# A change to a kernel

A Trainium2 kernel in raw Bass. Each change is traced through the code before it is run; then its result is given, and at the end why.

## The inputs

From the reference program:

~~~python
D_MODEL = 1024
BATCH = 1
SEQ = 512
DEPTH = 1
D_MIX = D_MODEL
D_POOL = D_MIX // 2
POOL_WINDOWS = (2, 4, 8, 16)
N_POOL_GROUPS = len(POOL_WINDOWS)
POOL_GROUP = D_POOL // N_POOL_GROUPS
D_GMLP = D_MIX - D_POOL
N_GMLP_HEADS = 8
GMLP_HEAD = D_GMLP // N_GMLP_HEADS
CHUNK = 128
D_FF = 2816
N_SUB = 3
N_MOD = 3
EPS = 1e-6
HALF_STEP = 0.5
kernel_name = "hybrid_pool_gmlp_macaron_adaln"
_drawn_inputs = setup_inputs
def setup_inputs(seed: int = 0) -> dict:
    key = jax.random.key(seed)
    ks = jax.random.split(key, 24)
    f32 = jnp.float32
    L, D = DEPTH, D_MODEL
    def nrm(k, shape, fan_in):
        return jax.random.normal(k, shape, f32) * (fan_in ** -0.5)
    def gain(k, shape):
        return 1.0 + 0.05 * jax.random.normal(k, shape, f32)
    return {
        "x": jax.random.normal(ks[0], (BATCH, SEQ, D), f32),
        "c": jax.random.normal(ks[1], (BATCH, D), f32),
        "w_ada": nrm(ks[2], (L, D, N_SUB * N_MOD * D), D),
        "b_ada": 0.02 * jax.random.normal(ks[3], (L, N_SUB * N_MOD * D), f32),
        "norm_ffn1_g": gain(ks[4], (L, D)),
        "ffn1_w_in": nrm(ks[5], (L, D, 2 * D_FF), D),
        "ffn1_w_out": nrm(ks[6], (L, D_FF, D), D_FF),
        "norm_mix_g": gain(ks[7], (L, D)),
        "w_mix_in": nrm(ks[8], (L, D, D_POOL + 2 * D_GMLP), D),
        "w_pool": nrm(ks[9], (L, N_POOL_GROUPS, POOL_GROUP, POOL_GROUP), POOL_GROUP),
        "pool_scale": gain(ks[10], (L, D_POOL)),
        "gmlp_ln_g": gain(ks[11], (L, D_GMLP)),
        "gmlp_ln_b": 0.02 * jax.random.normal(ks[12], (L, D_GMLP), f32),
        "w_spatial": nrm(ks[13], (L, N_GMLP_HEADS, CHUNK, CHUNK), CHUNK),
        "b_spatial": gain(ks[14], (L, N_GMLP_HEADS, CHUNK)),
        "w_mix_out": nrm(ks[15], (L, D_MIX, D), D_MIX),
        "norm_ffn2_g": gain(ks[16], (L, D)),
        "ffn2_w_in": nrm(ks[17], (L, D, 2 * D_FF), D),
        "ffn2_w_out": nrm(ks[18], (L, D_FF, D), D_FF),
        "norm_final_g": gain(ks[19], (D,)),
    }
def setup_inputs(seed=0):
    import zlib
    import numpy as np
    out = dict(_drawn_inputs(seed))
    spreads = {}
    factors = {'norm_ffn1_g': 2.728,
     'pool_scale': 2.871,
     'gmlp_ln_g': 4.97,
     'gmlp_ln_b': 27.477,
     'b_spatial': 3.495,
     'norm_ffn2_g': 3.579}
    for name, (base, spread) in spreads.items():
        noise = np.random.default_rng([zlib.crc32(name.encode()), seed]).standard_normal(out[name].shape)
        drawn = base * np.exp(spread * noise) if base else spread * noise
        out[name] = __import__('jax').numpy.asarray(drawn.astype(out[name].dtype))
    for name, factor in factors.items():
        out[name] = (out[name] * factor).astype(out[name].dtype)
    return out
~~~

## The kernel

This version passes the check below. Parts that the changes do not touch are left out, as marked.

~~~python
from contextlib import ExitStack
import concourse.bass as bass
from concourse import mybir
P = 128
F32 = mybir.dt.float32
F32R = mybir.dt.float32r
ALU = mybir.AluOpType
ACT = mybir.ActivationFunctionType
EPS = 1e-6
HALF_STEP = 0.5
POOL_WINDOWS = (2, 4, 8, 16)
PAD = max(POOL_WINDOWS)
def build_program(nc, x, c, w_ada, b_ada, norm_ffn1_g, ffn1_w_in, ffn1_w_out, norm_mix_g, w_mix_in,
                  w_pool, pool_scale, gmlp_ln_g, gmlp_ln_b, w_spatial, b_spatial, w_mix_out,
                  norm_ffn2_g, ffn2_w_in, ffn2_w_out, norm_final_g, out):
    T, D = x.shape[1], x.shape[2]
    F = ffn1_w_out.shape[1]
    HEADS = w_spatial.shape[1]
    HC = D // 2 // HEADS
    KD, KF, KH = D // P, F // P, D // 2 // P
    NT = T // P
    NMOD = w_ada.shape[2] // P
    TILES = 2 * KD
    KC = KF // 2
    FULL, HALF = TILES * P, KC * P
    UP1 = 0
    DOWN1 = UP1 + KF
    MIXIN = DOWN1 + 2 * KD
    MIXOUT = MIXIN + 2 + KD // 2
    UP2 = MIXOUT + KD // 2
    DOWN2 = UP2 + KF
    END = DOWN2 + 2 * KD
    assert T == 512 and KF % 2 == 0 and D == 1024 and HEADS * HC == D // 2 and HC == 64
    FIRST = 2 * KD
    UNIT = 2 * P
    UNITS = (NMOD - FIRST) // 2
    assert KF < UNITS <= KF + KD and (UNITS - KF) % 2 == 0
    KA = KD // 2
    LAG = 2
    KV = 5
# ... lines 41 to 45 left out
    NV = at
    ctx = ExitStack()
    with ctx:
        def sb(name, shape, dt=F32, scope=ctx):
            return scope.enter_context(nc.sbuf_tensor(name, shape, dt))
        def sem(name):
            return ctx.enter_context(nc.semaphore(name))
        xT = sb("xT", [P, KD, T])
        w_raw = sb("w_raw", [P, 2, FULL])
        w_hi = sb("w_hi", [P, 2, FULL], F32R)
        w_lo = sb("w_lo", [P, 2, FULL], F32R)
        ada_raw = sb("ada_raw", [P, 2, KA, UNIT])
        ada_acc = sb("ada_acc", [P, 2, UNIT])
        work = sb("work", [P, 3, T])
        ident = sb("ident", [P, P])
        ones = sb("ones", [P, P])
# ... lines 62 to 65 left out
        half_gate = sb("half_gate", [P, 2, KD])
        small = sb("small", [P, 64])
        with ExitStack() as over_h:
            vrow = sb("vrow", [P, P], F32, over_h)
# ... lines 70 to 73 left out
        with ExitStack() as over_a:
            ada_first = sb("ada_first", [P, KD, 2, KD, P], F32, over_a)
            acc_first = sb("acc_first", [P, KD, 2, P], F32, over_a)
            x_tok = sb("x_tok", [P, NT, D], F32, over_a)
        with ExitStack() as over_a:
            y_hi = sb("y_hi", [P, KD, T], F32R, over_a)
# ... lines 80 to 86 left out
            ln_b = sb("ln_b", [P, KH * P], F32, over_a)
            bias_t = sb("bias_t", [P, KH, P], F32, over_a)
            wp = sb("wp", [P, KH, P], F32, over_a)
            ws_raw = sb("ws_raw", [P, HEADS, P], F32, over_a)
            wsT = sb("wsT", [P, HEADS, P], F32, over_a)
        a_hi = sb("a_hi", [P, KF, T], F32R)
        a_lo = sb("a_lo", [P, KF, T], F32R)
        ps = ctx.enter_context(nc.psum_tensor("ps", [P, 8, T], F32))
        SUM, MOD = 6, 7
        MOD_ODD = 5
        mv = small[:, 0:2 * NT].rearrange("p (t s) -> p t s", s=2)
        rstd_in = small[:, 8:8 + NT]
        rstd = small[:, 12:12 + NT]
        minus_half = small[:, 16:16 + NT]
        inv_count = small[:, 20:20 + PAD]
        r_tok = small[:, 36:36 + NT]
        dummy = small[:, 40:41]
        eps_col = small[:, 41:42]
        stats = sb("stats", [P, NT, 6])
        raw_full = [sem("raw_full0"), sem("raw_full1")]
        hi_ready = sem("hi_ready")
        lo_ready = sem("lo_ready")
        chunk_done = sem("chunk_done")
        vec_full = sem("vec_full")
        x_full = sem("x_full")
        ws_full = sem("ws_full")
        first_full = [sem(f"first_full{k}") for k in range(KD)]
        ada_full = [sem("ada_full0"), sem("ada_full1")]
        mix_full = sem("mix_full")
        out_full = sem("out_full")
        consts = sem("consts")
        dve_const = sem("dve_const")
        ws_masked = sem("ws_masked")
        vec_T = sem("vec_T")
        vcol_ready = sem("vcol_ready")
        cact_ready = sem("cact_ready")
        first_step = sem("first_step")
        first_summed = sem("first_summed")
        first_taken = sem("first_taken")
        first_gain = sem("first_gain")
        mod_ready = sem("mod_ready")
        mod_link = sem("mod_link")
        x_T = sem("x_T")
        x_sq = sem("x_sq")
        x_copied = sem("x_copied")
        ws_T = sem("ws_T")
        ws_ready = sem("ws_ready")
        sum_done = sem("sum_done")
        sq_summed = sem("sq_summed")
        root_ready = sem("root_ready")
        diag_ready = sem("diag_ready")
        r_spread = sem("r_spread")
        scaled = sem("scaled")
        h_hi_ready = sem("h_hi_ready")
        h_ready = sem("h_ready")
        silu_ready = sem("silu_ready")
        prod_ready = sem("prod_ready")
        a_hi_ready = sem("a_hi_ready")
        a_ready = sem("a_ready")
        ada_link = sem("ada_link")
        ada_summed = sem("ada_summed")
        x_new = sem("x_new")
        sq_ready = sem("sq_ready")
        sq_added = sem("sq_added")
        v_gelu = sem("v_gelu")
        ln_stat = sem("ln_stat")
        ln_eps = sem("ln_eps")
# ... lines 154 to 175 left out
        def up_w(w):
            return w[0].rearrange("(k p) (s n) -> p k s n", p=P, s=2)
        def down_w(w):
            return w[0].rearrange("(s k p) n -> p s k n", p=P, s=2)
        def kpn(w):
            return w[0].rearrange("(k p) n -> p k n", p=P)
        w_ada_v = kpn(w_ada)
        def pair_view(ring, s):
            return ring[:, s].rearrange("p (s k n) -> p s k n", s=2, n=P)
        def half_view(ring, s):
            return ring[:, s, 0:HALF].rearrange("p (k n) -> p k n", n=P)
        def v_view(ring, s):
            return ring[:, s].rearrange("p (k n) -> p k n", n=KH * P)
        def mod_col(section, k):
            return mod[:, section * KD + k:section * KD + k + 1]
        def vec(name, k):
            return vcol[:, rows[name] + k:rows[name] + k + 1]
        block = ctx.enter_context(nc.Block())
        @block.sync
        def _(sp):
            def raw_free(chunk):
                if not (isinstance(chunk, int) and chunk < 2):
                    sp.wait_ge(lo_ready, chunk - 1)
            def load_pair(w, j, s, chunk):
                raw_free(chunk)
                for g in range(2):
                    sp.dma_start(pair_view(w_raw, s)[:, g], up_w(w)[:, :, g, bass.ds(j * P, P)])\
                      .then_inc(raw_full[s], 16)
            def load_two(w, col, s, chunk):
                raw_free(chunk)
                for g in range(2):
                    sp.dma_start(pair_view(w_raw, s)[:, g], kpn(w)[:, :, col + g * P:col + (g + 1) * P])\
                      .then_inc(raw_full[s], 16)
            def load_v(w, kq, s, chunk):
                raw_free(chunk)
                for g in range(2):
                    k0 = kq * 4 + 2 * g
                    sp.dma_start(v_view(w_raw, s)[:, 2 * g:2 * g + 2],
                                 kpn(w)[:, k0:k0 + 2, 2 * KH * P:3 * KH * P]).then_inc(raw_full[s], 16)
            def load_down(w, m, s, chunk):
                raw_free(chunk)
                for g, (k0, k1) in enumerate(((0, KC // 2), (KC // 2, KC))):
                    sp.dma_start(half_view(w_raw, s)[:, k0:k1], down_w(w)[:, s, k0:k1, bass.ds(m * P, P)])\
                      .then_inc(raw_full[s], 16)
            def load_ada(u):
                for s in range(2):
                    if not (isinstance(u, int) and u == 0):
                        sp.wait_ge(ada_link, u * KD - KA * (1 - s))
                    sp.dma_start(ada_raw[:, s], w_ada_v[:, s * KA:(s + 1) * KA,
                                                        bass.ds(u * UNIT + FIRST * P, UNIT)])\
                      .then_inc(ada_full[s], 16)
            def load_vec(name, v):
                n = v.shape[-1] // P
                sp.dma_start(vrow[rows[name]:rows[name] + n, :], v.rearrange("a (k p) -> (a k) p", p=P))\
                  .then_inc(vec_full, 16)
            def load_first(k):
                for sec in range(2):
                    sp.dma_start(ada_first[:, k, sec], w_ada_v[:, :, (sec * KD + k) * P:(sec * KD + k + 1) * P])\
                      .then_inc(first_full[k], 16)
            def load_x(t):
                sp.dma_start(x_tok[:, t, :], x[0, t * P:(t + 1) * P, :]).then_inc(x_full, 16)
            load_x(0)
            load_vec("c", c)
            load_vec("b_ada", b_ada)
            load_x(1)
            load_vec("g1", norm_ffn1_g)
            load_vec("gmix", norm_mix_g)
            load_x(2)
            load_vec("g2", norm_ffn2_g)
            load_vec("gfin", norm_final_g.rearrange("(a d) -> a d", a=1))
            load_x(3)
            load_vec("pool_scale", pool_scale)
            load_first(0)
            load_pair(ffn1_w_in, 0, 0, 0)
            load_first(1)
            load_pair(ffn1_w_in, 1, 1, 1)
            for k in range(2, KD):
                load_first(k)
            load_ada(0)
            for j in range(2):
                load_pair(ffn1_w_in, j + 2, j, UP1 + j + 2)
                load_ada(j + 1)
            with sp.Fori(1, KF // 2 - 1) as i:
                for s in range(2):
                    load_pair(ffn1_w_in, i * 2 + (s + 2), s, i * 2 + (s + 2 + UP1))
                    load_ada(i * 2 + (s + 1))
            load_ada(KF - 1)
            with sp.Fori(0, (UNITS - KF) // 2) as i:
                for q in range(2):
                    for s in range(2):
# ... lines 266 to 272 left out
            for q in range(2):
                load_two(w_mix_in, q * UNIT, q, MIXIN + 2 + q)
            sp.wait_ge(chunk_done, MIXIN)
            sp.dma_start(ws_raw[:], w_spatial[0].rearrange("h t s -> t h s")).then_inc(ws_full, 16)
            sp.dma_start(wp[:], w_pool[0].rearrange("g c d -> c g d")).then_inc(mix_full, 16)
            sp.dma_start(ln_g[:], gmlp_ln_g.to_broadcast([P, KH * P])).then_inc(mix_full, 16)
            sp.dma_start(ln_b[:], gmlp_ln_b.to_broadcast([P, KH * P])).then_inc(mix_full, 16)
            for h in range(HEADS):
                sp.dma_start(bias_t[(h % 2) * HC:(h % 2 + 1) * HC, h // 2, :],
                             b_spatial[0, h:h + 1, :].to_broadcast([HC, P])).then_inc(mix_full, 16)
            for q in range(2, 4):
                load_two(w_mix_in, q * UNIT, q % 2, MIXIN + 2 + q)
            for q in range(KD // 2):
                load_two(w_mix_out, q * UNIT, q % 2, MIXOUT + q)
            with sp.Fori(0, KF // 2) as i:
                for s in range(2):
                    load_pair(ffn2_w_in, i * 2 + s, s, i * 2 + s + UP2)
            with sp.Fori(0, KD) as m:
                for s in range(2):
                    load_down(ffn2_w_out, m, s, m * 2 + s + DOWN2)
            for t in (0, 1, 2, 3):
                if t == 1:
                    sp.wait_ge(y_out_act, 1)
                else:
                    sp.wait_ge(y_out_dve, max(t, 1))
                sp.dma_start(out[0, t * P:(t + 1) * P, :], out_tok[:, t, :]).then_inc(out_full, 16)
            sp.wait_ge(out_full, 16 * NT)
        @block.gpsimd
        def _(pool):
# ... lines 302 to 319 left out
            for g, w in enumerate(POOL_WINDOWS):
# ... lines 321 to 324 left out
                while d < w:
# ... lines 326 to 333 left out
                    if d < w:
                        ins.then_inc(win_link, 1)
                        link += 1
                        pool.wait_ge(win_link, link)
                    else:
                        ins.then_inc(win_ready, 1)
        @block.scalar
        def _(act):
            def split_hi(s, n, chunk):
                number, half = (chunk, chunk // 2) if isinstance(chunk, int) else chunk
                act.wait_ge(raw_full[s], half * 32 + 32)
                if not (isinstance(number, int) and number < 2):
                    act.wait_ge(chunk_done, number - 1)
                nc.scalar.copy(w_hi[:, s, 0:n], w_raw[:, s, 0:n]).then_inc(hi_ready, 1)
            def h_his(count0, shift_section):
                for k in range(KD):
                    act.wait_ge(scaled, count0 + k + 1)
                    nc.scalar.activation(h_hi[:, k, :], work[:, k % 2, :], ACT.Identity,
                                         bias=mod_col(shift_section, k)).then_inc(h_hi_ready, 1)
            def root(n):
                act.wait_ge(sum_done, n)
                nc.scalar.activation(r_tok, ps[:, SUM if n < 4 else MOD, 0:NT], ACT.Sqrt, bias=eps_col,
                                     scale=1.0 / D).then_inc(root_ready, 1)
            act.wait_ge(dve_const, 2)
            act.wait_ge(vcol_ready, 1)
            nc.scalar.activation(c_act[:], vcol[:, rows["c"]:rows["c"] + KD], ACT.Silu).then_inc(cact_ready, 1)
            for k in range(KD):
                act.wait_ge(x_T, k + 1)
                if k >= 2:
                    act.wait_ge(sq_summed, k - 1)
                nc.scalar.activation(work[:, k % 2, :], ps[:, k % 4, :], ACT.Square).then_inc(x_sq, 1)
            root(1)
            for s in range(2):
                split_hi(s, FULL, s)
            h_his(0, 0)
            def up_step(j, jn, s, n_next, nxt):
                act.wait_ge(chunk_done, nxt[0] - 1)
                if not (isinstance(jn, int) and jn == 0):
                    act.wait_ge(prod_ready, jn)
                nc.scalar.activation(work[:, 0, :], ps[:, 2 * s, :], ACT.Silu).then_inc(silu_ready, 1)
                split_hi(s, n_next, nxt)
                act.wait_ge(prod_ready, jn + 1)
                nc.scalar.copy(a_hi[:, bass.ds(j, 1), :], work[:, 1:2, :]).then_inc(a_hi_ready, 1)
            def up(base, nth):
                for j in range(2):
                    up_step(j, j + nth * KF, j, FULL, (base + j + 2, base // 2 + 1))
                with act.Fori(1, KF // 2 - 1) as i:
                    for s in range(2):
                        up_step(i * 2 + s, i * 2 + (s + nth * KF), s, FULL,
                                (i * 2 + (s + base + 2), i + (base // 2 + 1)))
                for s in range(2):
                    j = KF - 2 + s
                    up_step(j, j + nth * KF, s, HALF, (base + j + 2, (base + j + 2) // 2))
            def square(m, x_count, added):
                act.wait_ge(x_new, x_count + 1)
                act.wait_ge(sq_added, added)
                src = xT[:, m, :] if isinstance(m, int) else xT[:, bass.ds(m, 1), :]
                dst = work[:, 0, :] if isinstance(m, int) else work[:, 0:1, :]
                nc.scalar.activation(dst, src, ACT.Square).then_inc(sq_ready, 1)
            def copy_out(m):
                act.wait_ge(out_T, m + 1)
                src = ps[:, SUM, :].rearrange("p (t f) -> p t f", t=NT)
                nc.scalar.copy(out_tok[:, :, bass.ds(m * P, P)], src).then_inc(out_copied, 1)
            def down(base, x_count, sq_count, last):
                nc.scalar.activation(dummy, ones[:, 0:1], ACT.Sqrt)
                with act.Fori(0, KD - 1) as m:
                    for s in range(2):
                        split_hi(s, HALF, (m * 2 + (base + s + 2), m + (base // 2 + 1)))
                    square(m, m + x_count, m + (sq_count + 1))
                    if last:
                        copy_out(m)
                if not last:
                    split_hi(0, FULL, base + 2 * KD)
                square(KD - 1, x_count + KD - 1, sq_count + KD)
                if last:
                    copy_out(KD - 1)
            up(UP1, 0)
            down(DOWN1, 0, 0, False)
            root(2)
            h_his(KD, 3)
            split_hi(1, FULL, MIXIN + 1)
            split_hi(0, FULL, MIXIN + 2)
            split_hi(1, FULL, MIXIN + 3)
            for t in range(NT):
                act.wait_ge(chunk_done, MIXIN + 2)
                nc.scalar.activation(v_tok[:, t, :], ps[:, t, :], ACT.Gelu_apprx_tanh).then_inc(v_gelu, 1)
            for q in range(2):
                act.wait_ge(ws_T, q + 1)
                nc.scalar.copy(wsT[:, 4 * q:4 * q + 4, :],
                               ps[:, 6 + q, :].rearrange("p (h t) -> p h t", h=4)).then_inc(ws_ready, 1)
            for q in range(2):
                act.wait_ge(chunk_done, MIXIN + 3 + q)
                for g in range(2):
                    nc.scalar.copy(xa[:, 2 * q + g, PAD:PAD + T], ps[:, (4, 5, 0, 1)[2 * q + g], :])\
                        .then_inc(xa_ready, 1)
                split_hi(q, FULL, MIXIN + 4 + q)
            for q in range(2):
                act.wait_ge(chunk_done, MIXIN + 5 + q)
                for g in range(2):
                    nc.scalar.activation(u_gelu[:, 2 * q + g, :], ps[:, (2, 3, 4, 5)[2 * q + g], :],
                                         ACT.Gelu_apprx_tanh).then_inc(u_ready, 1)
                if q == 0:
                    split_hi(0, FULL, MIXOUT)
            for g in range(KH):
                act.wait_ge(mixed, g + 1)
                nc.scalar.activation(y_hi[:, g, :], ps[:, (6, 7, 0, 1)[g], :], ACT.Identity,
                                     scale=vec("pool_scale", g)).then_inc(y_hi_ready, 1)
            split_hi(1, FULL, MIXOUT + 1)
            for g in range(KH):
                act.wait_ge(y32_ready, g + 1)
                nc.scalar.copy(y_hi[:, KH + g, :], pooled[:, g, :]).then_inc(y_hi_ready, 1)
            nc.scalar.activation(dummy, ones[:, 0:1], ACT.Sqrt)
            for q in range(KD // 2):
                if q < KD // 2 - 1:
                    split_hi(q % 2, FULL, MIXOUT + 2 + q)
                for g in range(2):
                    m = 2 * q + g
                    square(m, KD + m, KD + m + 1)
            root(3)
            h_his(2 * KD, 6)
            split_hi(1, FULL, UP2 + 1)
            up(UP2, 1)
            down(DOWN2, 2 * KD, 2 * KD, True)
            root(4)
            act.wait_ge(r_ready, 4)
            act.wait_ge(out_copied, KD)
            nc.scalar.activation(out_tok[:, 1, :], out_tok[:, 1, :], ACT.Copy,
                                 scale=r_tok[:, 1:2]).then_inc(y_out_act, 1)
        @block.vector
        def _(dve):
            def split_lo(s, n, number):
                dve.wait_ge(hi_ready, number + 1)
                nc.vector.tensor_tensor(w_lo[:, s, 0:n], w_raw[:, s, 0:n], w_hi[:, s, 0:n].bitcast(F32),
                                        ALU.subtract).then_inc(lo_ready, 1)
            def diagonal(n):
                dve.wait_ge(root_ready, n + 1)
                nc.vector.reciprocal(r_tok, r_tok).then_inc(r_ready, 1)
                dve.wait_ge(r_ready, n + 1)
                nc.vector.tensor_tensor(
                    work[:, 2, :].rearrange("p (t q) -> p t q", t=NT),
                    ident[:].rearrange("p (a q) -> p a q", a=1).to_broadcast([P, NT, P]),
                    r_tok.rearrange("p (t a) -> p t a", a=1).to_broadcast([P, NT, P]), ALU.mult)\
                    .then_inc(diag_ready, 1)
            def scale_block(n, count0, k):
                if k >= 2:
                    dve.wait_ge(h_ready, count0 + k - 1)
                nc.vector.scalar_tensor_tensor(work[:, k % 2, :], xT[:, k, :], gs[:, n, k:k + 1],
                                               ps[:, SUM, :], ALU.mult, ALU.mult).then_inc(scaled, 1)
            def lo_block(count0, shift_section, k):
                dve.wait_ge(h_hi_ready, count0 + k + 1)
                nc.vector.scalar_tensor_tensor(
                    h_lo[:, k, :], work[:, k % 2, :], mod_col(shift_section, k),
                    h_hi[:, k, :].bitcast(F32), ALU.add, ALU.subtract).then_inc(h_ready, 1)
            def norm(n, count0, shift_section):
                dve.wait_ge(r_spread, n + 1)
                for k in range(KD):
                    scale_block(n, count0, k)
                    if k >= 1:
                        lo_block(count0, shift_section, k - 1)
                lo_block(count0, shift_section, KD - 1)
            def gains(n, name, scale_section):
                nc.vector.scalar_tensor_tensor(
                    gs[:, n, :], mod[:, scale_section * KD:(scale_section + 1) * KD], 1.0,
                    vcol[:, rows[name]:rows[name] + KD], ALU.add, ALU.mult).then_inc(mod_ready, 1)
            def take_mod(c0, c1, n):
                nc.vector.tensor_tensor(mod[:, c0:c1], ps[:, MOD, c0:c1],
                                        vcol[:, rows["b_ada"] + c0:rows["b_ada"] + c1], ALU.add)\
                    .then_inc(mod_link, 1)
                dve.wait_ge(mod_link, n)
            def ada_unit(u, s_acc):
                if not (isinstance(u, int) and u < 2):
                    dve.wait_ge(ada_summed, u - 1)
                for k in range(KD):
# ... lines 507 to 509 left out
                    if k == 0:
                        ins = nc.vector.tensor_scalar(ada_acc[:, s_acc, :], w, c_act[:, 0:1], None, ALU.mult)
                    else:
                        dve.wait_ge(ada_link, u * KD + k)
                        ins = nc.vector.scalar_tensor_tensor(ada_acc[:, s_acc, :], w, c_act[:, k:k + 1],
                                                             ada_acc[:, s_acc, :], ALU.mult, ALU.add)
                    ins.then_inc(ada_link, 1)
            def up_step(j, jn, s, base, n_next, ada):
# ... lines 518 to 520 left out
                if not (isinstance(jn, int) and jn == 0):
                    dve.wait_ge(a_ready, jn)
                nc.vector.tensor_tensor(work[:, 1, :], work[:, 0, :], ps[:, 2 * s + 1, :], ALU.mult)\
                    .then_inc(prod_ready, 1)
                split_lo(s, n_next, j + (base + 2))
                dve.wait_ge(a_hi_ready, jn + 1)
                if isinstance(j, int):
                    dst, prod, hi = a_lo[:, j, :], work[:, 1, :], a_hi[:, j, :]
                else:
                    dst, prod, hi = a_lo[:, bass.ds(j, 1), :], work[:, 1:2, :], a_hi[:, bass.ds(j, 1), :]
                nc.vector.tensor_tensor(dst, prod, hi.bitcast(F32), ALU.subtract).then_inc(a_ready, 1)
            def up(base, nth, ada):
                if ada:
                    for s in range(2):
                        up_step(s, s, s, base, FULL, ada)
                with dve.Fori(1 if ada else 0, KF // 2 - 1) as i:
                    for s in range(2):
                        up_step(i * 2 + s, i * 2 + (s + nth * KF), s, base, FULL, ada)
                for s in range(2):
                    j = KF - 2 + s
                    up_step(j, j + nth * KF, s, base, HALF, ada)
            def update(m, n_mm, bank, gate, x_dst):
                dve.wait_ge(chunk_done, n_mm)
                nc.vector.scalar_tensor_tensor(x_dst, ps[:, bank:bank + 1, :], gate, x_dst,
                                               ALU.mult, ALU.add).then_inc(x_new, 1)
            def add_squares(sq_n):
                dve.wait_ge(sq_ready, sq_n)
                nc.vector.tensor_tensor(work[:, 1, :], work[:, 1, :], work[:, 0, :], ALU.add)\
                    .then_inc(sq_added, 1)
            def final_gain(m, x_count):
                dve.wait_ge(x_new, x_count + 1)
                if not (isinstance(m, int) and m == 0):
                    dve.wait_ge(out_T, m)
                if isinstance(m, int):
                    src, g = xT[:, m, :], vec("gfin", m)
                else:
                    src, g = xT[:, bass.ds(m, 1), :], vcol[:, bass.ds(m + rows["gfin"], 1)]
                dst = work[:, 2, :] if isinstance(m, int) else work[:, 2:3, :]
                nc.vector.tensor_scalar(dst, src, g, None, ALU.mult).then_inc(yg_scaled, 1)
            def down(base, x_count, sq_count, gate_n, ada, last):
                dve.wait_ge(a_ready, (gate_n + 1) * KF)
                nc.vector.memset(work[:, 1, :], 0.0).then_inc(sq_added, 1)
                def block_of(m, bank, unit):
                    if unit is not None:
                        ada_unit(*unit)
                    if isinstance(m, int):
                        gate, x_dst = half_gate[:, gate_n, m:m + 1], xT[:, m:m + 1, :]
                    else:
                        gate, x_dst = half_gate[:, gate_n, bass.ds(m, 1)], xT[:, bass.ds(m, 1), :]
                    if not (isinstance(m, int) and m == KD - 1):
                        for s in range(2):
                            split_lo(s, HALF, m * 2 + (base + 2 + s))
                    elif not last:
                        split_lo(0, FULL, base + 2 * KD)
                    update(m, m * 2 + (base + 2), bank, gate, x_dst)
                    if last:
                        final_gain(m, m + x_count)
                    if not (isinstance(m, int) and m == KD - 1):
                        add_squares(m + (sq_count + 1))
                pairs = (UNITS - KF) // 2 if ada else KD // 2 - 1
                if last:
                    for q in range(2):
                        block_of(q, 4 + q, None)
                with dve.Fori(1 if last else 0, pairs) as i:
                    for q in range(2):
                        block_of(i * 2 + q, 4 + q, (i * 2 + (q + KF), q) if ada else None)
                for m in range(2 * pairs, KD):
                    block_of(m, 4 + m % 2, None)
            nc.vector.memset(ones[:], 1.0).then_inc(dve_const, 1)
            nc.vector.memset(eps_col, EPS).then_inc(dve_const, 1)
            for t in range(PAD):
                nc.vector.memset(inv_count[:, t:t + 1], 1.0 / (t + 1)).then_inc(dve_const, 1)
            dve.wait_ge(dve_const, 2 + PAD)
            dve.wait_ge(vec_T, 1)
            nc.vector.tensor_copy(vcol[:], ps[:, SUM, 0:NV]).then_inc(vcol_ready, 1)
            for k in range(KD):
                dve.wait_ge(x_T, k + 1)
                dve.wait_ge(x_sq, k + 1)
                nc.vector.tensor_copy(xT[:, k, :], ps[:, k % 4, :]).then_inc(x_copied, 1)
            dve.wait_ge(cact_ready, 1)
            def first_sum(k):
                dve.wait_ge(first_full[k], 32)
                for q in range(KV):
                    w, acc = ada_first[:, k, :, q, :], acc_first[:, k]
                    if q == 0:
                        ins = nc.vector.tensor_scalar(acc, w, c_act[:, 0:1], None, ALU.mult)
                    else:
                        dve.wait_ge(first_step, k * KV + q)
                        ins = nc.vector.scalar_tensor_tensor(acc, w, c_act[:, q:q + 1], acc,
                                                             ALU.mult, ALU.add)
                    ins.then_inc(first_step, 1)
            def first_block(k):
                def two(columns):
                    return columns.rearrange("p (s k) -> p s k", s=2)[:, :, k]
                dve.wait_ge(first_summed, k + 1)
                nc.vector.tensor_tensor(two(mod[:, 0:FIRST]), two(ps[:, MOD if k % 2 == 0 else MOD_ODD, 0:FIRST]),
                                        two(vcol[:, rows["b_ada"]:rows["b_ada"] + FIRST]), ALU.add)\
                    .then_inc(first_taken, 1)
                dve.wait_ge(first_taken, k + 1)
                nc.vector.scalar_tensor_tensor(gs[:, 0, k:k + 1], mod_col(1, k), 1.0, vec("g1", k),
                                               ALU.add, ALU.mult).then_inc(first_gain, 1)
                dve.wait_ge(first_gain, k + 1)
                scale_block(0, 0, k)
            first_sum(0)
            dve.wait_ge(consts, 2)
            diagonal(0)
            split_lo(0, FULL, 0)
            first_sum(1)
            split_lo(1, FULL, 1)
            dve.wait_ge(r_spread, 1)
            first_block(0)
            for k in range(2, KD):
                first_sum(k)
                first_block(k - 1)
                lo_block(0, 0, k - 2)
            first_block(KD - 1)
            lo_block(0, 0, KD - 2)
            lo_block(0, 0, KD - 1)
            up(UP1, 0, True)
            dve.wait_ge(ada_summed, KF - 1)
            take_mod(FIRST, FIRST + 2 * (KF - 1), 1)
            nc.vector.tensor_scalar(half_gate[:, 0, :], mod[:, 2 * KD:3 * KD], HALF_STEP, None, ALU.mult)\
                .then_inc(mod_ready, 1)
            dve.wait_ge(mod_ready, 1)
            down(DOWN1, 0, 0, 0, True, False)
            dve.wait_ge(ada_summed, UNITS)
            take_mod(FIRST + 2 * (KF - 1), NMOD, 2)
            gains(1, "gmix", 4)
            gains(2, "g2", 7)
# ... lines 650 to 711 left out
            nc.vector.tensor_tensor(y_lo[:, KD - 1, :], pooled[:, KH - 1, :],
                                    y_hi[:, KD - 1, :].bitcast(F32), ALU.subtract).then_inc(y_ready, 1)
            nc.vector.memset(work[:, 1, :], 0.0).then_inc(sq_added, 1)
            for q in range(KD // 2):
                if q < KD // 2 - 1:
                    split_lo(q % 2, FULL, MIXOUT + 2 + q)
                for g in range(2):
                    m = 2 * q + g
                    update(m, MIXOUT + q + 1, 2 * (q % 2) + g, mod_col(5, m), xT[:, m:m + 1, :])
                    if m < KD - 1:
                        add_squares(KD + m + 1)
# ... lines 723 to 726 left out
            down(DOWN2, 2 * KD, 2 * KD, 1, False, True)
            dve.wait_ge(root_ready, 4)
            nc.vector.reciprocal(r_tok, r_tok).then_inc(r_ready, 1)
            dve.wait_ge(r_ready, 4)
            dve.wait_ge(out_copied, KD)
            for t in (0, 2, 3):
                nc.vector.tensor_scalar(out_tok[:, t, :], out_tok[:, t, :], r_tok[:, t:t + 1], None, ALU.mult)\
                    .then_inc(y_out_dve, 1)
        @block.tensor
        def _(pe):
            def product(dst, w_h, w_l, a_h, a_l, start, stop):
                nc.tensor.matmul(dst, w_h, a_h, start=start, stop=False)
                nc.tensor.matmul(dst, w_h, a_l, start=False, stop=False)
                return nc.tensor.matmul(dst, w_l, a_h, start=False, stop=stop)
            def pair(s, number, banks, src_hi, src_lo, wait_k=None):
                pe.wait_ge(lo_ready, number + 1)
                hi, lo = pair_view(w_hi, s), pair_view(w_lo, s)
                for k in range(KD):
                    if wait_k:
                        wait_k(k)
                    for g in range(2):
                        ins = product(ps[:, banks[g], :], hi[:, g, k, :], lo[:, g, k, :],
                                      src_hi[:, k, :], src_lo[:, k, :], k == 0, k == KD - 1)
                ins.then_inc(chunk_done, 1)
            def sum_unit(u, s):
                pe.wait_ge(ada_link, u * KD + KD)
                for t in range(2):
                    if isinstance(u, int):
                        col = FIRST + 2 * u + t
                        dst = ps[:, MOD, col:col + 1]
                    else:
                        dst = ps[:, MOD, bass.ds(u * 2 + (FIRST + t), 1)]
                    ins = nc.tensor.matmul(dst, ada_acc[:, s, t * P:(t + 1) * P], ones[:, 0:1],
                                           start=True, stop=True)
                ins.then_inc(ada_summed, 1)
            def up(base, nth):
                def h_block(k):
                    pe.wait_ge(h_ready, (2 * nth) * KD + k + 1)
                def step(j, s):
                    pe.wait_ge(prod_ready, j + (nth * KF - 1))
                    pair(s, j + base, (2 * s, 2 * s + 1), h_hi, h_lo, h_block if isinstance(j, int) and j == 0 else None)
                if nth == 0:
                    for j in (2, 3):
                        step(j, j - 2)
                        if j == 2:
                            sum_unit(0, 0)
                        sum_unit(j - 1, 3 - j)
                    with pe.Fori(2, KF // 2) as i:
                        for s in range(2):
                            step(i * 2 + s, s)
                            sum_unit(i * 2 + (s - 1), 1 - s)
                else:
                    for j in range(2):
                        step(j, j)
                    with pe.Fori(1, KF // 2) as i:
                        for s in range(2):
                            step(i * 2 + s, s)
            def down(base, gate_n, x_count, ada, last):
                def block_of(m, bank):
                    if not (isinstance(m, int) and m < 2):
                        pe.wait_ge(x_new, m + (x_count - 1))
                    for s in range(2):
                        pe.wait_ge(lo_ready, m * 2 + (base + s + 1))
                        pe.wait_ge(a_ready, gate_n * KF + (KC if s == 0 else KF))
                        hi, lo = half_view(w_hi, s), half_view(w_lo, s)
                        for k in range(KC):
                            ins = product(ps[:, bank, :], hi[:, k, :], lo[:, k, :],
                                          a_hi[:, s * KC + k, :], a_lo[:, s * KC + k, :],
                                          s == 0 and k == 0, s == 1 and k == KC - 1)
                        ins.then_inc(chunk_done, 1)
                        if last and s == 0 and not (isinstance(m, int) and m == 0):
                            transpose_out(m - 1)
                    if ada and isinstance(m, int) and m == 0:
                        pe.wait_ge(mod_ready, 1)
                    if ada and not (isinstance(m, int) and KF + m > UNITS):
                        sum_unit(m + (KF - 1), 1 - bank % 2)
                for m in range(2):
                    block_of(m, 4 + m)
                with pe.Fori(1, KD // 2 - 1) as i:
                    for q in range(2):
                        block_of(i * 2 + q, 4 + q)
                for m in range(KD - 2, KD):
                    block_of(m, 4 + m % 2)
            def transpose_out(m):
                pe.wait_ge(yg_scaled, m + 1)
                if not (isinstance(m, int) and m == 0):
                    pe.wait_ge(out_copied, m)
                for t in range(NT):
                    ins = nc.tensor.transpose(ps[:, SUM, t * P:(t + 1) * P], work[:, 2, t * P:(t + 1) * P],
                                              ident[:])
                ins.then_inc(out_T, 1)
            def sum_columns(bank, src, start, stop):
                for t in range(NT):
                    ins = nc.tensor.matmul(ps[:, bank, t:t + 1], work[:, src, t * P:(t + 1) * P],
                                           ones[:, 0:1], start=start and t == 0, stop=stop and t == NT - 1,
                                           skip_group_check=True)
                return ins
            def sum_squares(sq_n, bank):
                pe.wait_ge(sq_added, sq_n)
                sum_columns(bank, 1, True, False)
                pe.wait_ge(sq_ready, sq_n)
                sum_columns(bank, 0, False, True).then_inc(sum_done, 1)
            def spread(n):
                pe.wait_ge(diag_ready, n + 1)
                nc.tensor.matmul(ps[:, SUM, :], ones[:], work[:, 2, :], start=True, stop=True)\
                    .then_inc(r_spread, 1)
            pe.wait_ge(consts, 2)
            pe.wait_ge(vec_full, 16 * len(rows))
            nc.tensor.transpose(ps[:, SUM, 0:NV], vrow[0:NV, :], ident[0:NV, 0:NV]).then_inc(vec_T, 1)
            pe.wait_ge(x_full, 16 * NT)
            pe.wait_ge(dve_const, 1)
            pe.wait_ge(vcol_ready, 1)
            def sum_x(k):
                pe.wait_ge(x_sq, k + 1)
                sum_columns(SUM, k % 2, k == 0, k == KD - 1).then_inc(sq_summed if k < KD - 1 else sum_done, 1)
            for k in range(KD):
                if k >= 4:
                    pe.wait_ge(x_copied, k - 3)
                for t in range(NT):
                    ins = nc.tensor.transpose(ps[:, k % 4, t * P:(t + 1) * P],
                                              x_tok[:, t, k * P:(k + 1) * P], ident[:])
                ins.then_inc(x_T, 1)
                if k >= 1:
                    sum_x(k - 1)
            sum_x(KD - 1)
            spread(0)
            for k in range(KD + LAG):
                if k < KD:
                    bank = MOD if k % 2 == 0 else MOD_ODD
                    pe.wait_ge(first_full[k], 32)
                    if k >= 2:
                        pe.wait_ge(first_gain, k - 1)
                    for sec in range(2):
                        for q in range(KV, KD):
                            nc.tensor.matmul(ps[:, bank, sec * KD + k:sec * KD + k + 1],
                                             ada_first[:, k, sec, q, :], c_act[:, q:q + 1],
                                             start=sec == 0 and q == KV, stop=False, skip_group_check=True)
                    pe.wait_ge(first_step, (k + 1) * KV)
                    for sec in range(2):
                        ins = nc.tensor.matmul(ps[:, bank, sec * KD + k:sec * KD + k + 1],
                                               acc_first[:, k, sec, :], ones[:, 0:1],
                                               start=False, stop=sec == 1, skip_group_check=True)
                    ins.then_inc(first_summed, 1)
# ... lines 870 to 882 left out
            down(DOWN1, 0, 0, True, False)
            sum_squares(KD, SUM)
            spread(1)
            for s in range(2):
# ... lines 887 to 916 left out
            for g in range(KH):
                pe.wait_ge(u_ready if g < 2 else y_ready, 2)
                for n in range(NT):
                    for i in range(2):
# ... lines 921 to 925 left out
            def y_block(k):
                pe.wait_ge(y_ready, k + 1)
            for q in range(KD // 2):
                if q == 0:
                    pe.wait_ge(y_ready, KH)
                elif q == 1:
                    pe.wait_ge(y32_ready, 2)
                else:
                    pe.wait_ge(x_new, KD + 2 * (q - 1))
                pair(q % 2, MIXOUT + q, (2 * (q % 2), 2 * (q % 2) + 1), y_hi, y_lo, y_block if q == 0 else None)
            sum_squares(2 * KD, SUM)
            spread(2)
            up(UP2, 1)
            down(DOWN2, 1, 2 * KD, False, True)
            transpose_out(KD - 1)
            sum_squares(3 * KD, MOD)
_INS = ["x", "c", "w_ada", "b_ada", "norm_ffn1_g", "ffn1_w_in", "ffn1_w_out", "norm_mix_g", "w_mix_in",
        "w_pool", "pool_scale", "gmlp_ln_g", "gmlp_ln_b", "w_spatial", "b_spatial", "w_mix_out",
        "norm_ffn2_g", "ffn2_w_in", "ffn2_w_out", "norm_final_g"]
def kernel(**inputs):
# ... lines 946 to 951 left out
    for name in _INS:
        a = _np.ascontiguousarray(inputs[name])
        arrays[f"in_{name}_dram"] = a
        args.append(nc.dram_tensor(f"in_{name}_dram", a.shape, _mybir.dt.from_np(a.dtype),
                                   kind="ExternalInput").ap())
    x = inputs["x"]
    args.append(nc.dram_tensor("out_dram", x.shape, _mybir.dt.from_np(_np.dtype(x.dtype)),
# ... lines 959 to 963 left out
~~~

## The check

Each version is built for the chip and then run in the instruction-level simulator with its race detector on. The run must end, and the outputs must be finite and agree with the reference within bounds. A version can fail by a data race, a semaphore race, a deadlock, NaN or inf, wrong values, a read of memory that it has not written, or a refusal by the build. The simulator fills memory that was never written with NaN and refuses most reads of bytes that still belong to an earlier tile. The race detector takes semaphore waits and drains, with what follows from them, as order. Queue order serves between TensorE's matmuls and transposes, except in the row-tile case below; on another engine it does not order a compute instruction's write after an earlier compute instruction's read, whatever the distance. It also counts as data races, when nothing orders them, two engines on one PSUM bank and 32-partition quadrant, reads included; two matmuls from different row tiles of one tiling mode into one bank and quadrant; and two Pool instructions in which different Q7 cores both read or both write the same 16 partitions, the cores being counted from each operand's start partition. A wait on an engine's compute instruction covers its earlier compute instructions. Most reads of SBUF or PSUM bytes last written under another tensor's name are refused, padding included.

## Change 1, to the kernel above

~~~diff
--- before.py
+++ after.py
@@ -102,13 +102,14 @@
         r_tok = small[:, 36:36 + NT]
         dummy = small[:, 40:41]
         eps_col = small[:, 41:42]
+        sum_tok = small[:, 42:42 + NT]
         stats = sb("stats", [P, NT, 6])
         raw_full = [sem("raw_full0"), sem("raw_full1")]
         hi_ready = sem("hi_ready")
         lo_ready = sem("lo_ready")
         chunk_done = sem("chunk_done")
         vec_full = sem("vec_full")
-        x_full = sem("x_full")
+        x_full = [sem(f"x_full{t}") for t in range(NT)]
         ws_full = sem("ws_full")
         first_full = [sem(f"first_full{k}") for k in range(KD)]
         ada_full = [sem("ada_full0"), sem("ada_full1")]
@@ -128,11 +129,11 @@
         mod_link = sem("mod_link")
         x_T = sem("x_T")
         x_sq = sem("x_sq")
-        x_copied = sem("x_copied")
+        x_even = sem("x_even")
+        x_odd = sem("x_odd")
         ws_T = sem("ws_T")
         ws_ready = sem("ws_ready")
         sum_done = sem("sum_done")
-        sq_summed = sem("sq_summed")
         root_ready = sem("root_ready")
         diag_ready = sem("diag_ready")
         r_spread = sem("r_spread")
@@ -233,7 +234,7 @@
                     sp.dma_start(ada_first[:, k, sec], w_ada_v[:, :, (sec * KD + k) * P:(sec * KD + k + 1) * P])\
                       .then_inc(first_full[k], 16)
             def load_x(t):
-                sp.dma_start(x_tok[:, t, :], x[0, t * P:(t + 1) * P, :]).then_inc(x_full, 16)
+                sp.dma_start(x_tok[:, t, :], x[0, t * P:(t + 1) * P, :]).then_inc(x_full[t], 16)
             load_x(0)
             load_vec("c", c)
             load_vec("b_ada", b_ada)
@@ -355,14 +356,19 @@
                 nc.scalar.activation(r_tok, ps[:, SUM if n < 4 else MOD, 0:NT], ACT.Sqrt, bias=eps_col,
                                      scale=1.0 / D).then_inc(root_ready, 1)
             act.wait_ge(dve_const, 2)
+            for t in range(NT):
+                act.wait_ge(x_full[t], 16)
+                if t:
+                    act.wait_ge(x_sq, t)
+                nc.scalar.activation(work[:, 0:2, :].rearrange("p a t -> p (a t)"), x_tok[:, t, :], ACT.Square,
+                                     accum_out=sum_tok[:, t:t + 1]).then_inc(x_sq, 1)
             act.wait_ge(vcol_ready, 1)
             nc.scalar.activation(c_act[:], vcol[:, rows["c"]:rows["c"] + KD], ACT.Silu).then_inc(cact_ready, 1)
-            for k in range(KD):
+            act.wait_ge(x_sq, NT)
+            nc.scalar.activation(r_tok, sum_tok, ACT.Sqrt, bias=eps_col, scale=1.0 / D).then_inc(root_ready, 1)
+            for k in range(1, KD, 2):
                 act.wait_ge(x_T, k + 1)
-                if k >= 2:
-                    act.wait_ge(sq_summed, k - 1)
-                nc.scalar.activation(work[:, k % 2, :], ps[:, k % 4, :], ACT.Square).then_inc(x_sq, 1)
-            root(1)
+                nc.scalar.copy(xT[:, k, :], ps[:, k % 4, :]).then_inc(x_odd, 1)
             for s in range(2):
                 split_hi(s, FULL, s)
             h_his(0, 0)
@@ -593,10 +599,9 @@
             dve.wait_ge(dve_const, 2 + PAD)
             dve.wait_ge(vec_T, 1)
             nc.vector.tensor_copy(vcol[:], ps[:, SUM, 0:NV]).then_inc(vcol_ready, 1)
-            for k in range(KD):
+            for k in range(0, KD, 2):
                 dve.wait_ge(x_T, k + 1)
-                dve.wait_ge(x_sq, k + 1)
-                nc.vector.tensor_copy(xT[:, k, :], ps[:, k % 4, :]).then_inc(x_copied, 1)
+                nc.vector.tensor_copy(xT[:, k, :], ps[:, k % 4, :]).then_inc(x_even, 1)
             dve.wait_ge(cact_ready, 1)
             def first_sum(k):
                 dve.wait_ge(first_full[k], 32)
@@ -628,6 +633,8 @@
             first_sum(1)
             split_lo(1, FULL, 1)
             dve.wait_ge(r_spread, 1)
+            dve.wait_ge(x_even, KD // 2)
+            dve.wait_ge(x_odd, KD // 2)
             first_block(0)
             for k in range(2, KD):
                 first_sum(k)
@@ -833,22 +840,19 @@
             pe.wait_ge(consts, 2)
             pe.wait_ge(vec_full, 16 * len(rows))
             nc.tensor.transpose(ps[:, SUM, 0:NV], vrow[0:NV, :], ident[0:NV, 0:NV]).then_inc(vec_T, 1)
-            pe.wait_ge(x_full, 16 * NT)
+            for t in range(NT):
+                pe.wait_ge(x_full[t], 16)
+            pe.wait_ge(vcol_ready, 1)
             pe.wait_ge(dve_const, 1)
-            pe.wait_ge(vcol_ready, 1)
-            def sum_x(k):
-                pe.wait_ge(x_sq, k + 1)
-                sum_columns(SUM, k % 2, k == 0, k == KD - 1).then_inc(sq_summed if k < KD - 1 else sum_done, 1)
             for k in range(KD):
                 if k >= 4:
-                    pe.wait_ge(x_copied, k - 3)
+                    pe.wait_ge(x_odd if k % 2 else x_even, (k - 4) // 2 + 1)
                 for t in range(NT):
                     ins = nc.tensor.transpose(ps[:, k % 4, t * P:(t + 1) * P],
                                               x_tok[:, t, k * P:(k + 1) * P], ident[:])
                 ins.then_inc(x_T, 1)
-                if k >= 1:
-                    sum_x(k - 1)
-            sum_x(KD - 1)
+            pe.wait_ge(x_even, KD // 2)
+            pe.wait_ge(x_odd, KD // 2)
             spread(0)
             for k in range(KD + LAG):
                 if k < KD:
~~~

### Trace

1. The diff, in its order:
 - `sum_tok = small[:, 42:42 + NT]` is a new view of `small`, columns 42 to 45.
 - `x_full` becomes four semaphores, one per token tile.
 - `x_copied` becomes `x_even` and `x_odd`; `sq_summed` goes.
 - `load_x(t)` increments `x_full[t]`.
 - ScalarE: four Squares of `x_tok` into `work[:, 0:2]` with `accum_out` to `sum_tok`, then Silu, then a Sqrt from `sum_tok` into `r_tok`. Its loop then copies odd k from PSUM banks 1 and 3 to `xT`. The old Square loop and `root(1)` go.
 - VectorE copies only even k (banks 0 and 2), and waits for both copy semaphores before `first_block(0)`.
 - TensorE waits on four `x_full`, waits per parity in the transpose loop, and waits for both copy counts before `spread(0)`. `sum_x` goes, with its increments of `sq_summed` and `sum_done`.

2. Columns of `small` (64 wide): `mv` 0:8, `rstd_in` 8:12, `rstd` 12:16, `minus_half` 16:20, `inv_count` 20:36, `r_tok` 36:40, `dummy` 40, `eps_col` 41, `sum_tok` 42:46. Is there an overlap? None among the named views, and 46 is below 64.

3. The input tiles. Each `x_full[t]` receives one DMA's 16, and ScalarE and TensorE wait for 16 on each. The Trainium skill's page on DMA says that only the full 16 means the data landed. With one DMA per semaphore, no other DMA can supply the count, so both readers of `x_tok` are covered.

4. The new Squares. The source `x_tok[:, t, :]` is [128, 1024]; the destination `work[:, 0:2, :]` flattens to [128, 1024]. Both are float32 in SBUF and legal for ScalarE. All four write the same bytes of `work`: t = 0 has no predecessor, t = 1 waits `x_sq` 1, t = 2 waits 2, t = 3 waits 3. The Sqrt waits `x_sq` 4 before reading `sum_tok`, so all four columns are written first. `eps_col` is the second `dve_const` increment, covered by `act.wait_ge(dve_const, 2)`.

5. Does VectorE overwrite `work` too early? `scale_block(0, 0, 0)` writes `work[:, 0, :]` after `diagonal(0)`, whose first line is `dve.wait_ge(root_ready, 1)`. The increment is on the new Sqrt, issued after the wait for `x_sq` 4. That orders the Squares before the VectorE writes, and also `r_tok` before the reciprocal.

6. The transpose loop on TensorE, banks k % 4:
 - k = 0 to 3 write banks 0 to 3 with no wait.
 - k = 4 writes bank 0 after `x_even` 1, the copy of k = 0. k = 5 writes bank 1 after `x_odd` 1, the copy of k = 1.
 - k = 6 waits `x_even` 2, k = 7 waits `x_odd` 2.
 VectorE touches only banks 0 and 2 here, ScalarE only 1 and 3, each after `x_T` k + 1. No two engines meet on a bank. Both copy semaphores end at 4, which is KD // 2.

7. Is there a cycle in the opening? ScalarE needs `x_full`, then `vcol_ready`, which VectorE gives after the first TensorE transpose. TensorE then transposes k = 0 to 3 unaided; ScalarE copies 1 and 3, VectorE 0 and 2, and the rest follows. `spread(0)` waits `diag_ready` 1, which comes from `diagonal(0)` after the Sqrt. The chain runs forward.

8. `c_act` is read by TensorE in the first-gain loop. The path is Silu, then Sqrt with `root_ready`, then `diagonal(0)`, then `diag_ready`, which `spread(0)` waits for. A wait on the Sqrt covers the earlier Silu. `vcol` in bank SUM is read before `vcol_ready`, which TensorE waits for before `spread(0)` rewrites that bank. `xT` at odd k is read by VectorE only after `dve.wait_ge(x_odd, KD // 2)`.

9. `x_tok` shares its space with later tensors, such as `a_hi`. ScalarE's reads of it are completed by `act.wait_ge(x_sq, NT)`, long before `a_hi` is written, and TensorE's reads precede `x_T`. Nothing there is left unordered.

10. What went with the removed block: `sum_x(7)` incremented `sum_done`, as `sq_summed if k < KD - 1 else sum_done`. Do the remaining waits on `sum_done` still count right? The helper is unchanged: `act.wait_ge(sum_done, n)`, called as `root(2)`, `root(3)`, `root(4)`. The remaining printed increments are `sum_columns(bank, 0, False, True).then_inc(sum_done, 1)` in `sum_squares`, called three times. Before the change the values were 1 from `sum_x`, then 2, 3, 4, matching `root(1)` to `root(4)`. After it they are 1, 2, 3.

11. Following that at run time. `down(DOWN1, ...)` ends on TensorE and `sum_squares(KD, SUM)` brings `sum_done` to 1. ScalarE reaches `root(2)` and waits for 2. TensorE goes to `spread(1)`, which waits `diag_ready` 2. `diagonal(1)` waits `root_ready` 2, and `root_ready` stands at 1, from the new Sqrt. The second `sum_squares(2 * KD, SUM)` lies behind `spread(1)` on TensorE. So ScalarE waits on TensorE, TensorE on VectorE, VectorE on ScalarE.

12. Could a left-out line supply the missing count? Parts of the VectorE and TensorE programs are omitted, and none is altered by the diff. In the passing code the four printed increments already match the four waits exactly, so a hidden extra one would have let `root` run a step early. Even so, this rests on the printed lines.

13. Weighing. Columns, bank hand-offs, `x_tok` waits and `work` ordering in the opening all close by named waits, so no race is met before the first feed-forward ends. The fault that remains is certain on every schedule: `root(2)` needs `sum_done` 2 while only 1 can ever arrive. The forecast is a hang after the first `down`, with the engines waiting on each other for ever.

Verdict before the run: it deadlocks (chance of passing: 3 in 100).

### Result

The version deadlocked.

~~~text
DeadlockException: Deadlock detected!
simulate(): machine quiescent with 32 timeline(s) still parked — deadlock:
  core 0 I-1494: parked on SemWait { wait: SyncWait { sync_type: semaphore, id: 142, ant_name: Some("root_ready"), wait_mode: sem_ge_imm, wait_value: Some(2), wait_reg: None }, receive_overhead_ns: 7 }
  core 0 I-2950: parked on SemWait { wait: SyncWait { sync_type: semaphore, id: 143, ant_name: Some("diag_ready"), wait_mode: sem_ge_imm, wait_value: Some(2), wait_reg: None }, receive_overhead_ns: 29 }
[cut]
~~~

## Trying a fix

Steps 10 and 11 found this. The printed message parks I-1494 on `root_ready` 2 and I-2950 on `diag_ready` 2; the rest is cut. The repair must count `sum_done` without `sum_x`: `root` waits for n - 1, which mends all three remaining calls at once.

~~~diff
--- before.py
+++ after.py
@@ -353,5 +353,5 @@
                                          bias=mod_col(shift_section, k)).then_inc(h_hi_ready, 1)
             def root(n):
-                act.wait_ge(sum_done, n)
+                act.wait_ge(sum_done, n - 1)
                 nc.scalar.activation(r_tok, ps[:, SUM if n < 4 else MOD, 0:NT], ACT.Sqrt, bias=eps_col,
                                      scale=1.0 / D).then_inc(root_ready, 1)
~~~

`root(2)`, `root(3)` and `root(4)` now wait for 1, 2 and 3, exactly what the three `sum_squares` calls supply. Each later sum stands behind a `spread` or further work that needs the previous root, so no wait passes early. `root_ready` still ends at 4, because the new Sqrt gives the first count. The remaining risk is a left-out wait on a changed semaphore, or a late fault that the deadlock hid; the printed orders close, so a pass is likely. Chance of passing: 92 in 100.

The patched version passed the check.

The run confirms that the wait for `n - 1` clears the deadlock and that the opening and the later counts pass the check; the patched version was not run on a chip. The patch cures the fault, adds no order beyond the lost count, and gives up no part of the change. The call numbers stay as they were, so `SUM if n < 4 else MOD` needs no edit. The printed code shows no other place to mend.

## Why change 1 failed

The rule comes from the code: a wait must not ask for more than the increments that can precede it. Before the change, `sum_x(KD - 1)` supplied the first count of `sum_done`, so every `root(n)` found its n. A chip would hang too (not run); the Trainium skill's page on debugging hangs lists unsatisfiable semaphore waits as a cause.

The trace in hindsight. The forecast was right, by the real cause. Step 10 decided it, by asking what the removed `sum_x` had supplied, and step 11 closed the cycle, naming both waits that the message prints.

Step 12 touched the left-out TensorE and VectorE lines and said its count rested on the printed ones; the parked waits and the pass of the patched version agree with that count. The patched version differs from the failing one only in the count that `root` waits for. For the simulator, its pass bears out the orders that steps 3 to 6 trace, the `x_tok` waits and the bank hand-offs by parity among them.

Step 9 names `a_hi` as a tensor over `x_tok`. By the printed sizes `x_tok` lies 72 to 88 KiB into its scope and `a_hi` takes only 44 KiB; if the tensors are placed one after another from the same start, `a_lo`, at 44 to 88 KiB, is over it. VectorE writes `a_lo`, after its waits for `root_ready` 1, which covers the Squares, and for `x_odd` 4, which covers the transposes, so the order that step 9 looked for holds there too.

To carry over. When a change removes a block that increments a counted semaphore, recount every later wait on it, and check every choice keyed to the same number, such as the bank in `root(n)`.
